# A change to a kernel

A Trainium2 kernel in raw Bass. Each change is traced through the code before it is run; then its result is given, and at the end why.

## The inputs

From the reference program:

~~~python
D_MODEL = 1024
BATCH = 1
SEQ = 1024
DEPTH = 1
HEAD_DIM = 64
N_HEADS_DIL = 8
N_HEADS_NA = 8
D_DIL = N_HEADS_DIL * HEAD_DIM
D_NA = N_HEADS_NA * HEAD_DIM
D_MIX = D_DIL + D_NA
DIL_PATTERNS = ((128, 1), (512, 4), (2048, 16))
DIL_BLOCK = 64
GRID_W = 64
NA_KH = 8
NA_KW = 16
NA_QCB = NA_KW
NA_KCB = 2 * NA_KW
D_FF = 2816
N_MOD = 9
DEEPNORM_ALPHA = (2.0 * DEPTH) ** 0.25
DEEPNORM_BETA = (8.0 * DEPTH) ** -0.25
LN_EPS = 1e-5
NEG_INF = -1e30
kernel_name = "hybrid_dilated_neighbourhood_macaron_encoder"
_drawn_inputs = setup_inputs
def setup_inputs(seed: int = 0) -> dict:
    key = jax.random.key(seed)
    ks = jax.random.split(key, 20)
    f32 = jnp.float32
    L, D = DEPTH, D_MODEL
    def nrm(k, shape, scale):
        return jax.random.normal(k, shape, f32) * scale
    x = nrm(ks[0], (BATCH, SEQ, D), 1.0)
    c = nrm(ks[1], (BATCH, D), 1.0)
    w_ada = nrm(ks[2], (L, D, N_MOD * D), D ** -0.5)
    b_ada = nrm(ks[3], (L, N_MOD * D), 0.02)
    ffn1_w_gate = nrm(ks[4], (L, D, D_FF), D ** -0.5 * DEEPNORM_BETA)
    ffn1_w_up = nrm(ks[5], (L, D, D_FF), D ** -0.5 * DEEPNORM_BETA)
    ffn1_w_down = nrm(ks[6], (L, D_FF, D), D_FF ** -0.5 * DEEPNORM_BETA)
    qk_a = nrm(ks[7], (L, D, 2 * D_DIL), D ** -0.5)
    v_a = nrm(ks[8], (L, D, D_DIL), D ** -0.5 * DEEPNORM_BETA)
    qk_b = nrm(ks[9], (L, D, 2 * D_NA), D ** -0.5)
    v_b = nrm(ks[10], (L, D, D_NA), D ** -0.5 * DEEPNORM_BETA)
    w_in = jnp.concatenate([qk_a, v_a, qk_b, v_b], axis=-1)
    rpb = nrm(ks[11], (L, N_HEADS_NA, 2 * NA_KH - 1, 2 * NA_KW - 1), 0.1)
    w_out = nrm(ks[12], (L, D_MIX, D), D_MIX ** -0.5 * DEEPNORM_BETA)
    ffn2_w_gate = nrm(ks[13], (L, D, D_FF), D ** -0.5 * DEEPNORM_BETA)
    ffn2_w_up = nrm(ks[14], (L, D, D_FF), D ** -0.5 * DEEPNORM_BETA)
    ffn2_w_down = nrm(ks[15], (L, D_FF, D), D_FF ** -0.5 * DEEPNORM_BETA)
    ln_g = 1.0 + nrm(ks[16], (L, 3, D), 0.02)
    ln_b = nrm(ks[17], (L, 3, D), 0.02)
    return {"x": x, "c": c, "w_ada": w_ada, "b_ada": b_ada,
            "ffn1_w_gate": ffn1_w_gate, "ffn1_w_up": ffn1_w_up, "ffn1_w_down": ffn1_w_down,
            "w_in": w_in, "rpb": rpb, "w_out": w_out,
            "ffn2_w_gate": ffn2_w_gate, "ffn2_w_up": ffn2_w_up, "ffn2_w_down": ffn2_w_down,
            "ln_g": ln_g, "ln_b": ln_b}
def setup_inputs(seed=0):
    import zlib
    import numpy as np
    out = dict(_drawn_inputs(seed))
    spreads = {}
    factors = {'b_ada': 8.0, 'rpb': 8.0}
    for name, (base, spread) in spreads.items():
        noise = np.random.default_rng([zlib.crc32(name.encode()), seed]).standard_normal(out[name].shape)
        drawn = base * np.exp(spread * noise) if base else spread * noise
        out[name] = __import__('jax').numpy.asarray(drawn.astype(out[name].dtype))
    for name, factor in factors.items():
        out[name] = (out[name] * factor).astype(out[name].dtype)
    return out
~~~

## The kernel

This version passes the check below. Parts that the changes do not touch are left out, as marked.

~~~python
import math
from contextlib import ExitStack
import concourse.bass as bass
import concourse.mybir as mybir
import numpy as np
F32 = mybir.dt.float32
F32R = mybir.dt.float32r
ALU = mybir.AluOpType
ACT = mybir.ActivationFunctionType
AX = mybir.AxisListType
P = 128
S = 1024
D = 1024
F = 2816
N_MOD = 9
KT = D // P
TT = S // P
NB = 512
HALVES = S // NB
# ... lines 20 to 23 left out
M_FIRST = N_MOD * D - M_LATER
ALPHA = 2.0 ** 0.25
EPS = 1e-5
HD = 64
HEADS = 8
HP = HEADS // 2
BIG = 1e30
CL = 4
CQ = P // CL
CK = S // CL
BAND = 256
BAND_W = 384
CLS_W = CK + CK - CQ
A_W = BAND_W + CLS_W
A_PAD = 2 * A_W + 256
NAT = (0, 1, TT - 2, TT - 1)
OFFS = tuple(range(HD, S - P - HD + 1, P))
A_VT = len(NAT) + len(OFFS) + 2 * CL
ROWS, COLS = 16, 64
QR, QC = 8, 16
KH, KW = 8, 16
KR, KC = 12, 32
B_K = KR * KC
CBS = COLS // QC
RBS = ROWS // QR
RC = 4
TAB_R, TAB_W = 23, 64
# ... lines 51 to 53 left out
KIND = (0, 1, 1, 2)
# ... lines 55 to 61 left out
    count = (np.abs(rel_cls) <= 64).astype(np.float64) + (rel_cls % 4 == 0)
# ... lines 63 to 65 left out
        cls = np.where(count > 0, s * 4 * np.abs(rel_cls) - np.log(np.maximum(count, 1)), BIG)
        at = (h % 2) * A_W
# ... lines 68 to 72 left out
        for cb in range(CBS):
# ... lines 74 to 85 left out
    def sb(self, name, shape, dt=F32):
        return self.stack.enter_context(self.nc.sbuf_tensor(name, shape, dt))
    def ps(self, name, shape, dt=F32):
        return self.stack.enter_context(self.nc.psum_tensor(name, shape, dt))
    def sem(self, name):
        return self.nc.alloc_semaphore(name=name)
# ... lines 92 to 95 left out
    rows = M_FIRST // P
    in_ld, w_ld = top.sem("m_in_ld"), [top.sem(f"m_w_ld{b}") for b in range(n)]
    x_ld = [top.sem(f"m_x_ld{t}") for t in range(TT)]
    b_ld, grid_ld, summed = top.sem("m_b_ld"), top.sem("m_grid_ld"), top.sem("m_summed")
# ... lines 100 to 102 left out
    zeroed, neg = top.sem("m_zeroed"), top.sem("m_neg")
# ... lines 104 to 107 left out
        grid = a.sb("m_grid", [rows, P])
# ... lines 109 to 112 left out
        raw = a.sb("m_raw", [HEADS, nr, nw])
# ... lines 114 to 210 left out
        self.count = 0
# ... lines 212 to 232 left out
        first, last = self.groups[g][0], self.groups[g][-1]
        mean, var, std, y_, a_, b_, r, nb = (self.sm[:, first:last + 1, i] for i in range(12, 20))
# ... lines 235 to 242 left out
        self.nc.scalar.activation(to, of, ACT.Identity, bias=self.sm[:, t, 19:20],
                                  scale=self.sm[:, t, 18:19]).then_inc(self.normed, 1)
class Leaving:
    ON_POOL = 2
    def __init__(self, nc, top, a, tag, acc, rows, lng, lnb, out=None):
        self.nc, self.acc, self.rows, self.lng, self.lnb, self.out = nc, acc, rows, lng, lnb, out
# ... lines 249 to 255 left out
    def store(self, sp):
        if self.out is None:
            return
        for t in range(TT):
            if t < self.ON_POOL:
                sp.wait_ge(self.shifted_p, t + 1)
            else:
                sp.wait_ge(self.shifted_v, (t + 1 if t < TT - 2 else TT) - self.ON_POOL)
            sp.dma_start(self.out[P * t:P * t + P, :], self.acc[:, t, :]).then_inc(self.stored, 16)
        sp.wait_ge(self.stored, 16 * TT)
    def affine(self, pool):
        nc, acc, rows = self.nc, self.acc, self.rows
# ... lines 268 to 287 left out
    def finish(self, dve, first=ON_POOL):
# ... lines 289 to 299 left out
def boundary_phase(nc, top, tag, acc, mod_col, ident, ut_hi, ut_lo, enter, nrm=None, store=None, prefetch=None,
                   loaded=(), split_first=None, begin=None, mods=None):
    def sem(name):
        return top.sem(f"{tag}_{name}")
    stored, scaled = sem("stored"), sem("scaled")
    ready = nrm is not None
    tr_done, hi_done, lo_done = sem("tr"), sem("hi"), sem("lo")
    mod_done = [sem("mod_v"), sem("mod_s")]
    w_hi, w_lo = sem("w_hi"), sem("w_lo")
# ... lines 309 to 311 left out
    MB = 4
# ... lines 313 to 442 left out
    def sb(self, name, shape, dt=F32):
        out = self.at(name, shape, self.end - self.base, dt)
        self.end += -(-4 * math.prod(shape[1:]) // 32) * 32
        return out
    def at(self, name, shape, offset, dt=F32):
        return self.nc.alloc_sbuf_tensor_at(name, shape, dt, offset=self.base + offset)
NU_F = 2 * PAIRS
HK = KT // 2
# ... lines 451 to 455 left out
PLAIN = 16
# ... lines 457 to 469 left out
        self.raw = m.sb(tag + "_raw", [P, 2, KT, 2 * P])
# ... lines 471 to 495 left out
        self.rows = m.at(tag + "_rows", [P, 2, D], at_h + 4 * SLOT * 6)
# ... lines 497 to 503 left out
def ffn_phase(nc, top, tag, mem, weights, j_mod, gate, resid, acc, mod_col, ident, hid, h_in, ada, lng, lnb, out,
              ready, keep):
    def sem(name):
        return top.sem(f"{tag}_{name}")
    seq = product_order()
    at = {x: PLAIN + n for n, x in enumerate(seq)}
# ... lines 510 to 514 left out
    raw, ops, sums, uh, ul, b1m, nrm = mem.raw, mem.ops, mem.sums, mem.uh, mem.ul, mem.b1m, mem.nrm
    flat = acc[:, :, :].rearrange("p t d -> p (t d)").rearrange("p (b n) -> p b n", n=NB)
# ... lines 517 to 536 left out
    tr_done, mod_done = sem("tr"), [sem("mod_v"), sem("mod_s")]
    hi0, lo0, hi_a, lo_a, hi_b, lo_b = sem("hi0"), sem("lo0"), sem("hi_a"), sem("lo_a"), sem("hi_b"), sem("lo_b")
    t_done, t_hi, t_lo = sem("t_done"), sem("t_hi"), sem("t_lo")
    s_done, w_hi, w_lo, mm = sem("s_done"), sem("w_hi"), sem("w_lo"), sem("mm")
# ... lines 541 to 547 left out
    AW = 256
# ... lines 549 to 553 left out
        a_ld, b_ld, a_st = ([sem(f"{x}{i}") for i in range(2)] for x in ("a_ld", "b_ld", "a_st"))
        a_mm, a_part, a_row = sem("a_mm"), sem("a_part"), sem("a_row")
    with ExitStack() as st:
# ... lines 557 to 561 left out
        TURN = (6, 7, 2, 5)
# ... lines 563 to 916 left out
            def out_of_banks(j, i):
                s = j % 2
                if i == 2:
                    combine(j, 0, c11, YB[s], t1_out, t_(j, 0), at[j, 2])
                if i == 3:
                    combine(j, 1, c12, ZB[s], t2_out, t_(j, 2), at[j, 3])
                if i == 7:
                    combine(j, 2, c22, XB[s], t5_out, t_(j, 1), at[j, 7])
                if i == 4 and j % 2:
                    q = j // 2
                    dve.wait_ge(mm, at[j, 4] + 1)
                    dve.wait_ge(c21_s, q)
                    dve.wait_ge(p_st[3], 16 * q)
                    nc.vector.tensor_tensor(prod(3), sil(3), ps[:, XB[s], :], ALU.mult).then_inc(pr, 1)
# ... lines 931 to 1072 left out
        def _(pe):
            def turn(y):
                if ln is not None:
                    pe.wait_ge(ln.normed, TT // 2 * (y // KT + 1))
                if y >= 4:
                    pe.wait_ge(mod_done[y % 2], (y - 4) // 2 + 1)
                k = y if y < KT else half1(y)
                for g in range(TT // 2):
                    done = nc.tensor.transpose(ps[:, TURN[y % 4], P * g:P * g + P],
                                               nrm[y // KT][:, g, P * k:P * k + P], ident[:, :])
                done.then_inc(tr_done, 1)
            def multiply(bank, o, high, low, fresh, closed):
                wh, wl = op(o)
                for k in range(HK):
                    for m, (l, r) in enumerate(((wh, high), (wh, low), (wl, high))):
                        done = nc.tensor.matmul(ps[:, bank, :], l[:, k, :], r[:, k, :],
                                                start=fresh and k == 0 and m == 0,
                                                stop=closed and k == HK - 1 and m == 2, skip_group_check=True)
                done.then_inc(mm, 1)
            def plain_product(p):
                half, kk, j, f = plain(p)
                o = p % 8
                pe.wait_ge(w_lo, o + 1)
# ... lines 1096 to 1104 left out
            def product(j, i):
                s, u = j % 2, j - 2
                pe.wait_ge(w_lo, op_at(j, i) + 1)
# ... lines 1108 to 1133 left out
            def modulate(h):
# ... lines 1135 to 1140 left out
                for j in range(4):
                    k = HK * (h % 2) + j
                    done = nc.tensor.matmul(ps[32 * j:32 * j + 1, 6 + c % 2, 0:AW], cs[:, k:k + 1], aws[h % 2][:, j, :],
                                            start=h % 2 == 0, stop=h % 2 == 1, skip_group_check=True)
                done.then_inc(a_mm, 1)
# ... lines 1146 to 1158 left out
            def bank_free(b):
                if b < 3:
                    pe.wait_ge((c21_s, c11, c12)[b], (PAIRS - 1, NU_F - 3, NU_F - 3)[b])
                elif b < 6:
                    pe.wait_ge((pr, c11, c12)[b - 3], (4 * PAIRS, NU_F - 2, NU_F - 2)[b - 3])
                else:
                    if ada is not None:
                        pe.wait_ge(a_row, ROUNDS)
            def down(n, tiles):
# ... lines 1168 to 1170 left out
                for b in [2 * t + i for t in tiles for i in range(2)]:
                    if p == 0 and g == 0:
                        bank_free(b)
                    elif p == 0:
                        pe.wait_ge(d_gated, b + 1)
                    t = b // 2
                    for c in range(2):
                        for m, (l, r) in enumerate(((mem.hdh, mem.wdh), (mem.hdh, mem.wdl), (mem.hdl, mem.wdh))):
                            done = nc.tensor.matmul(ps[:, b, :], l[n % 3][:, c, P * t:P * t + P],
# ... lines 1180 to 1182 left out
                    if n < 2 * PAIRS - LAST or n == 2 * PAIRS - 1:
                        done.then_inc(d_mm, 1)
            for n in range(2 * PAIRS - LAST):
                down(n, range(4))
            for tiles in ((0, 1), (2,), (3,)):
                for n in range(2 * PAIRS - LAST, 2 * PAIRS):
                    down(n, tiles)
def band_start(t):
    return min(max(P * t - HD, 0), S - BAND)
def value_tiles_a():
    return ([(P * n, 1) for n in NAT] + [(o, 1) for o in OFFS]
            + [(CL * P * c + r, CL) for r in range(CL) for c in range(2)])
def products(dil, half):
    out = []
    if not dil:
        for cb in range(CBS // HALVES):
            for rc in range(ROWS // RC):
                users = [(cb * RBS + rb, rc - rb) for rb in range(RBS) if 0 <= rc - rb < KR // RC]
                out.append((rc * CBS + half * CBS // HALVES + cb, users, None))
        return out
    for v, (start, step) in enumerate(value_tiles_a()):
        if step != 1:
            continue
        users = []
        for t in range(TT // HALVES):
            w0 = band_start(half * TT // HALVES + t)
            users += [(t, ch) for ch in range(BAND // P) if w0 + P * ch == start]
        if users:
            out.append((v, users, None))
    for r in range(CL):
        for c in range(CK // P):
            out.append((len(NAT) + len(OFFS) + 2 * r + c, [(t, BAND // P + c) for t in range(TT // HALVES)], r))
    return out
def load_projections(eng, raw, w_in, at, loaded):
    w_v = w_in.rearrange("(k p) n -> p k n", p=P)
    for j in range(3):
        eng.dma_start(raw[:, :, j, :], w_v[:, :, bass.ds(at + j * D // 2, P)]).then_inc(loaded, 16)
def attention_phase(nc, top, tag, w_in, w_at, w_next, y_at, ut_hi, ut_lo, scratch, ident, bias_in, tab, y_t,
                    weights, pj, begun, ahead=None):
    dil = tag == "a"
    NC = 4 if dil else 3
    W = NC * P
    HT = TT // HALVES
    NV = A_VT if dil else (ROWS // RC) * CBS
    VB = 4
# ... lines 1228 to 1332 stand in the diff
                for rr in range(QR):
                    at = (QR - 1 - rr) * TAB_W
                    pool.dma_start(runs[QC * rr:QC * rr + QC, :, 0:RUN],
                                   tab[:, 2 * p:2 * p + 2, at:at + RUN]).then_inc(r_ld, 16)
# ... lines 1337 to 1347 stand in the diff
                            m = mask[:, rb * 3 + kind].rearrange("p (r w) -> p r w", w=KC)
                            b = bias[:, i, rb * 3 + kind].rearrange("p (r w) -> p r w", w=KC)
                            nc.gpsimd.tensor_tensor(b, run, m, ALU.add).then_inc(b_ready, 1)
            if ahead is not None:
# ... lines 1352 to 1441 stand in the diff
                    of = o[:, half, :].rearrange("p (t r m) -> p t r m", r=CL, m=CQ)
# ... lines 1443 to 1547 stand in the diff
                            to = to.rearrange("p (t r m) -> p t r m", r=CL, m=CQ)[:, :, cls]
                            of = pt[:, i, :, users[0][1], CQ * cls:CQ * cls + CQ]
                        else:
                            t, ch = users[0]
                            to = to[:, P * t:P * (t + len(users))]
                            of = pt[:, i, t, ch]
                            if len(users) == 2:
# ... lines 1555 to 1586 stand in the diff
            sp.dma_start(w[:, b, :], w_out[P * b:P * b + P, :]).then_inc(loaded, 16)
        sp.dma_start(gates, gate.broadcast_to([P, D])).then_inc(loaded, 16)
    def scale(pool):
        pool.wait_ge(loaded, 48)
        for b in range(2):
            nc.gpsimd.tensor_tensor(w[:, b, :], w[:, b, :], gates, ALU.mult).then_inc(scaled, 1)
    return load, scale
def output_projection_phase(nc, top, w_out, y_t, h_t, ut_hi, ut_lo, acc, w, gates, lng, lnb):
    y_ld = [top.sem(f"o_y_ld{b}") for b in range(2)]
    w_ld = [top.sem(f"o_w_ld{b}") for b in range(2)]
    h_ld, scaled = top.sem("o_h_ld"), top.sem("o_scaled")
    y_hi, y_lo, w_hi, w_lo = top.sem("o_y_hi"), top.sem("o_y_lo"), top.sem("o_w_hi"), top.sem("o_w_lo")
    mm, out = top.sem("o_mm"), top.sem("o_out")
    NT = TT * HALVES
    BANKS = 8
    with ExitStack() as st:
        a = Parts(nc, st)
        y = a.sb("o_y", [P, 2, S])
        wh = a.sb("o_wh", [P, KT, D], F32R)
        wl = a.sb("o_wl", [P, KT, D], F32R)
        ps = a.ps("o_ps", [P, BANKS, NB])
        leaving = Leaving(nc, top, a, "o", acc, a.sb("o_rows", [P, 2, D]), lng, lnb)
        block = st.enter_context(nc.Block())
        @block.sync
        def _(sp):
            for k in range(KT):
                b = k % 2
                if k >= 2:
                    sp.wait_ge(y_lo, k - 1)
                    sp.wait_ge(w_lo, k - 1)
                    sp.dma_start(w[:, b, :], w_out[P * k:P * k + P, :]).then_inc(w_ld[b], 16)
                sp.dma_start(y[:, b, :], y_t[k]).then_inc(y_ld[b], 16)
            sp.dma_start(acc[:, :, :], h_t.rearrange("(t p) d -> p t d", p=P)).then_inc(h_ld, 16)
            leaving.load(sp)
        @block.gpsimd
        def _(pool):
            for k in range(2, KT):
                pool.wait_ge(w_ld[k % 2], 16 * (k // 2))
                nc.gpsimd.tensor_tensor(w[:, k % 2, :], w[:, k % 2, :], gates, ALU.mult).then_inc(scaled, 1)
            leaving.affine(pool)
        @block.scalar
        def _(act):
            for k in range(KT):
                if k >= 2:
                    act.wait_ge(scaled, k - 1)
                nc.scalar.copy(wh[:, k, :], w[:, k % 2, :]).then_inc(w_hi, 1)
                act.wait_ge(y_ld[k % 2], 16 * (k // 2 + 1))
                nc.scalar.copy(ut_hi[:, k, :], y[:, k % 2, :]).then_inc(y_hi, 1)
            leaving.normalise(act)
        @block.vector
        def _(dve):
            for k in range(KT):
                dve.wait_ge(w_hi, k + 1)
                nc.vector.tensor_tensor(wl[:, k, :], w[:, k % 2, :], wh[:, k, :].bitcast(F32),
                                        ALU.subtract).then_inc(w_lo, 1)
                dve.wait_ge(y_hi, k + 1)
                nc.vector.tensor_tensor(ut_lo[:, k, :], y[:, k % 2, :], ut_hi[:, k, :].bitcast(F32),
                                        ALU.subtract).then_inc(y_lo, 1)
            dve.wait_ge(h_ld, 16)
            for j in range(NT):
                cols = slice(NB * (j % 2), NB * (j % 2) + NB)
                dve.wait_ge(mm, j + 1)
                nc.vector.tensor_tensor(acc[:, j // 2, cols], ps[:, j % BANKS, :], acc[:, j // 2, cols],
                                        ALU.add).then_inc(out, 1)
# ... lines 1651 to 1658 left out
        def _(pe):
            def block_of(j, k):
                t, half = j // 2, j % 2
                for n, (l, r) in enumerate(((ut_hi, wh), (ut_hi, wl), (ut_lo, wh))):
                    last = nc.tensor.matmul(ps[:, j % BANKS, :], l[:, k, P * t:P * t + P],
                                            r[:, k, NB * half:NB * half + NB],
                                            start=(k == 0 and n == 0), stop=(k == KT - 1 and n == 2))
                if k == KT - 1:
                    last.then_inc(mm, 1)
            for k in range(KT):
                pe.wait_ge(w_lo, k + 1)
# ... lines 1670 to 1676 left out
def kernel_program(nc, x, c, w_ada, b_ada, g1, u1, d1, w_in, rpb, w_out, g2, u2, d2, ln_g, ln_b,
# ... lines 1678 to 1681 left out
    y_t = nc.dram_tensor("mixed_turned", [KT, P, S], F32, kind="Internal").ap()
# ... lines 1683 to 1687 left out
        ident = top.sb("ident", [P, P])
# ... lines 1689 to 1711 left out
            ut_hi = own.sb("ut_hi", [P, KT, S], F32R)
            ut_lo = own.sb("ut_lo", [P, KT, S], F32R)
# ... lines 1714 to 1762 left out
~~~

## The check

Each version is built for the chip and then run in the instruction-level simulator with its race detector on. The run must end, and the outputs must be finite and agree with the reference within bounds. A version can fail by a data race, a semaphore race, a deadlock, NaN or inf, wrong values, a read of memory that it has not written, or a refusal by the build. The simulator fills memory that was never written with NaN and refuses most reads of bytes that still belong to an earlier tile.

## Change 1, to the kernel above

~~~diff
--- before.py
+++ after.py
@@ -1228,105 +1228,157 @@
     NVG = -(-NV // VB)
     UN = 2 * HT
     NU = HALVES * UN
+    U = HP * NU
     NPJ = 3 * HALVES
     LAG = 3
-    PROJECTED = (2, 1, 0)
+    SPREAD = 9
+    FULL = 3 * KT
+    LAST_W = HP if w_next is not None else HP - 1
     def sem(name):
         return top.sem(f"{tag}_{name}")
-    w_ld, b_ld, w_hi, w_lo = sem("w_ld"), sem("b_ld"), sem("w_hi"), sem("w_lo")
+    w_ld, b_ld, w_hi, w_lo = [sem(f"w_ld{j}") for j in range(3)], sem("b_ld"), sem("w_hi"), sem("w_lo")
     zeroed, pj_mm, pj_v, pj_s = sem("zeroed"), sem("pj_mm"), sem("pj_v"), sem("pj_s")
     v_tr, v_out, qk, low, exped = sem("v_tr"), sem("v_out"), sem("qk"), sem("low"), sem("exped")
     rec, divided, p_tr, p_out = sem("rec"), sem("divided"), sem("p_tr"), sem("p_out")
     pv, y_out, y_st, b_ready, r_ld = sem("pv"), sem("y_out"), sem("y_st"), sem("b_ready"), sem("r_ld")
+    def outputs(p):
+        return [(j, half) for j in ((2, 1, 0) if p == 0 else (1, 0, 2)) for half in range(HALVES)]
+    def output_at(p, j, half):
+        return NPJ * p + outputs(p).index((j, half))
+    def taken(n, by_vector):
+        count = 0
+        for m in range(n + 1):
+            j, half = outputs(m // NPJ)[m % NPJ]
+            count += j == 0 or (half == 0) == by_vector
+        return count
+    def split_at(g, j):
+        return 3 * (g - 1) + ((2, 1, 0) if g == 1 else (1, 0, 2)).index(j) + 1
+    def values_due(s):
+        p, g = s // NU, s % NU - LAG - 1
+        return (p, g) if 1 <= p < HP and 0 <= g < NVG else None
+    def half_due(s):
+        h = (s - LAG) // UN - 1
+        return h if s >= LAG and (s - LAG) % UN == 0 and 0 <= h < 2 * HP else None
+    def ended_in(s):
+        p, m = s // NU, s % NU
+        if s < 0 or p + 1 >= HP:
+            return []
+        return [(p + 1, i) for i in range(NPJ) if SPREAD * m < FULL * (i + 1) <= SPREAD * (m + 1)]
+    turns = [("v", 0, g) for g in range(NVG)]
+    for s in range(U + LAG + 1):
+        if LAG <= s < U + LAG:
+            turns.append(("t", s - LAG))
+        if values_due(s):
+            turns.append(("v", *values_due(s)))
+    turn_at = {x: n for n, x in enumerate(turns)}
     with ExitStack() as st:
         a = Parts(nc, st)
         raw, wh, wl = weights
-        q = a.sb(tag + "_q", [P, 2, S])
-        kv = a.sb(tag + "_kv", [P, 2 if dil else 1, S])
+        q = a.sb(tag + "_q", [P, 2, 2, S])
+        keys = a.sb(tag + "_k", [P, 2, S])
         t_s = a.sb(tag + "_t", [P, 2, W])
         ex = a.sb(tag + "_ex", [P, 2, W])
         pn = a.sb(tag + "_pn", [P, 2, W])
         sm = a.sb(tag + "_sm", [P, 2, 4])
-        y = a.sb(tag + "_y", [P, S])
+        flat = scratch[:, :, :].rearrange("p t d -> p (t d)")
+        pt_flat = flat[:, 0:2 * HT * W].rearrange("p (h x) -> p h x", h=2)
+        pt = pt_flat.rearrange("p h (t c q) -> p h t c q", t=HT, c=NC)
+        at_v = TT * D // 2
+        vt = flat[:, at_v:at_v + NV * P].rearrange("p (v f) -> p v f", v=NV)
         if dil:
-            kc = a.sb("a_kc", [P, CL, CK])
-            bias = a.sb("a_bias", [P, A_PAD])
+            v = a.sb("a_v", [P, S])
+            kc = a.sb("a_kc", [P, 2, CL, CK])
+            bias = a.sb("a_bias", [P, 2, A_PAD])
+            y = a.sb("a_y", [P, S])[:, :]
         else:
             runs = a.sb("b_runs", [P, 2, RUN_R * TAB_W])
             mask = a.sb("b_mask", [P, RBS * 3, B_K])
             bias = a.sb("b_bias", [P, 2, RBS * 3, B_K])
-            vc = a.sb("b_vc", [P, CBS, ROWS, KC])
-        flat = scratch[:, :, :].rearrange("p t d -> p (t d)")
-        pt_flat = flat[:, 0:2 * HT * W].rearrange("p (h x) -> p h x", h=2)
-        pt = pt_flat.rearrange("p h (t c q) -> p h t c q", t=HT, c=NC)
-        vt = flat[:, TT * D // 2:TT * D // 2 + NV * P].rearrange("p (v f) -> p v f", v=NV)
+            y = flat[:, 2 * HT * W:2 * HT * W + S]
+            vc = flat[:, at_v + NV * P:at_v + NV * P + CBS * ROWS * KC].rearrange("p (b r c) -> p b r c", b=CBS, r=ROWS)
         sc = a.ps(tag + "_sc", [P, 2, NB])
         tr = a.ps(tag + "_tr", [P, 2, NB])
         o = a.ps(tag + "_o", [P, 2, NB])
         block = st.enter_context(nc.Block())
-        def project(p, j, eng):
+        def take(p, i, eng):
             on_vector = eng is nc.vector
             copy = nc.vector.tensor_copy if on_vector else nc.scalar.copy
-            i = 0 if on_vector else 1
-            for half in range(HALVES) if j == 0 else [i]:
-                eng.wait_ge(pj_mm, NPJ * p + 2 * PROJECTED.index(j) + half + 1)
-                if j == 0:
-                    rows = slice(HD * i, HD * i + HD)
-                    if dil:
-                        to = q[rows, i, NB * half:NB * half + NB].rearrange("p (t r m) -> p t r m", r=CL, m=CQ)
-                        of = pj[rows, half, :].rearrange("p (t m r) -> p t r m", r=CL, m=CQ)
-                    else:
-                        to = q[rows, i, :].rearrange("p (c b r w) -> p c b r w", c=CBS, b=RBS,
-                                                     r=QR)[:, :, half]
-                        of = pj[rows, half, :].rearrange("p (r c w) -> p c r w", r=QR, c=CBS)
-                    if on_vector:
-                        ins = nc.vector.tensor_scalar(to, of, -HD ** -0.5, None, ALU.mult)
-                    else:
-                        ins = nc.scalar.activation(to, of, ACT.Copy, scale=-HD ** -0.5)
-                elif j == 2 and not dil:
+            head = 0 if on_vector else 1
+            j, half = outputs(p)[i]
+            if j != 0 and half != head:
+                return
+            eng.wait_ge(pj_mm, NPJ * p + i + 1)
+            if j == 0:
+                rows = slice(HD * head, HD * head + HD)
+                if dil:
+                    to = q[rows, p % 2, head, NB * half:NB * half + NB].rearrange("p (t r m) -> p t r m", r=CL, m=CQ)
+                    of = pj[rows, half, :].rearrange("p (t m r) -> p t r m", r=CL, m=CQ)
+                else:
+                    to = q[rows, p % 2, head, :].rearrange("p (c b r w) -> p c b r w", c=CBS, b=RBS,
+                                                           r=QR)[:, :, half]
+                    of = pj[rows, half, :].rearrange("p (r c w) -> p c r w", r=QR, c=CBS)
+                if on_vector:
+                    ins = nc.vector.tensor_scalar(to, of, -HD ** -0.5, None, ALU.mult)
+                else:
+                    ins = nc.scalar.activation(to, of, ACT.Copy, scale=-HD ** -0.5)
+            elif j == 1:
+                if dil:
+                    m0 = CK // HALVES * half
+                    copy(kc[:, p % 2, :, m0:m0 + CK // HALVES], pj[:, half, :].rearrange("p (m r) -> p r m", r=CL))
+                ins = copy(keys[:, p % 2, NB * half:NB * half + NB], pj[:, half, :])
+            else:
+                if p >= 1:
+                    eng.wait_ge(v_tr, NVG * p)
+                if dil:
+                    ins = copy(v[:, NB * half:NB * half + NB], pj[:, half, :])
+                else:
                     for cb in range(CBS):
                         ins = copy(vc[:, cb, QR * half:QR * half + QR, :],
                                    pj[:, half, :].rearrange("p (r c) -> p r c", c=COLS)[:, :, KC0[cb]:KC0[cb] + KC])
-                else:
-                    if j == 1 and dil:
-                        m0 = CK // HALVES * half
-                        copy(kc[:, :, m0:m0 + CK // HALVES], pj[:, half, :].rearrange("p (m r) -> p r m", r=CL))
-                    ins = copy(kv[:, j - 1, NB * half:NB * half + NB], pj[:, half, :])
-                ins.then_inc(pj_v if on_vector else pj_s, 1)
-        def over_pairs(engine, pair):
-            pair(0, True, False)
-            with engine.Fori(1, HP - 1) as p:
-                pair(p, False, False)
-            pair(HP - 1, False, True)
+            ins.then_inc(pj_v if on_vector else pj_s, 1)
         @block.sync
         def _(sp):
-            def pair(p, first, last):
-                if not last or w_next is not None:
-                    if not first:
-                        sp.wait_ge(w_lo, p)
-                    load_projections(sp, raw, w_in, w_next if last else (p + 1) * P + w_at, w_ld)
-                if last and ahead is not None:
-                    sp.wait_ge(w_lo, HP - 1)
+            def load_part(g, j):
+                if g >= 2:
+                    sp.wait_ge(w_lo, split_at(g - 1, j))
+                at = w_next if g == HP else g * P + w_at
+                sp.dma_start(raw[:, :, j, :], w_in.rearrange("(k p) n -> p k n", p=P)[
+                    :, :, at + j * D // 2:at + j * D // 2 + P]).then_inc(w_ld[j], 16)
+            def load_bias(p):
+                if p >= 2:
+                    sp.wait_ge(low, NU * (p - 1))
+                sp.dma_start(bias[:, p % 2, :], bias_in[:, p, :]).then_inc(b_ld, 16)
+            def store(p):
+                sp.wait_ge(y_out, HALVES * (p + 1))
+                sp.dma_start(y_t[p + y_at], y).then_inc(y_st, 16)
+            for j in (2, 1, 0):
+                load_part(1, j)
+            if dil:
+                load_bias(0)
+                load_bias(1)
+            else:
+                sp.dma_start(mask[:, :, :], bias_in).then_inc(b_ld, 16)
+            for p in range(HP):
+                if p + 2 <= LAST_W:
+                    for j in (1, 0, 2):
+                        load_part(p + 2, j)
+                if p == HP - 1 and ahead is not None:
+                    sp.wait_ge(w_lo, split_at(LAST_W, 2))
                     ahead[0](sp)
-                if dil:
-                    if not first:
-                        sp.wait_ge(low, NU * p)
-                    sp.dma_start(bias[:, :], bias_in[:, bass.ds(p, 1), :].rearrange("p o w -> p (o w)")
-                                 ).then_inc(b_ld, 16)
-                sp.wait_ge(y_out, HALVES * (p + 1))
-                sp.dma_start(y_t[bass.ds(p + y_at, 1)].rearrange("o p s -> (o p) s"), y[:, :]
-                             ).then_inc(y_st, 16)
-            if not dil:
-                sp.dma_start(mask[:, :, :], bias_in).then_inc(b_ld, 16)
-            over_pairs(sp, pair)
+                if p >= 1:
+                    store(p - 1)
+                if dil and 2 <= p + 1 < HP:
+                    load_bias(p + 1)
+            store(HP - 1)
             sp.wait_ge(y_st, 16 * HP)
         @block.gpsimd
         def _(pool):
             for i in range(2):
-                nc.gpsimd.memset(q[HD * (1 - i):HD * (2 - i), i, :], 0.0).then_inc(zeroed, 1)
+                for par in range(2):
+                    nc.gpsimd.memset(q[HD * (1 - i):HD * (2 - i), par, i, :], 0.0).then_inc(zeroed, 1)
             if dil:
                 return
-            pool.wait_ge(zeroed, 2)
+            pool.wait_ge(zeroed, 4)
             for p in range(HP):
                 if p >= 1:
                     pool.wait_ge(b_ready, 2 * RBS * 3 * p)
@@ -1337,11 +1389,11 @@
                 pool.wait_ge(r_ld, 16 * QR * (p + 1))
                 if p == 0:
                     pool.wait_ge(b_ld, 16)
-                else:
-                    pool.wait_ge(low, NU * p)
-                for i in range(2):
+                for kind in range(3):
+                    if p >= 1:
+                        pool.wait_ge(low, NU * (p - 1) + (4, 12, 16)[kind])
                     for rb in range(RBS):
-                        for kind in range(3):
+                        for i in range(2):
                             r0, c0 = 4 - 4 * rb, QC - 8 * kind
                             run = runs[:, i, :].rearrange("p (r w) -> p r w", w=TAB_W)[
                                 :, r0:r0 + KR, c0:c0 + KC]
@@ -1352,90 +1404,106 @@
                 ahead[1](pool)
         @block.scalar
         def _(act):
-            def split(p):
-                act.wait_ge(w_ld, 48 * p)
-                act.wait_ge(pj_mm, NPJ * p)
-                nc.scalar.copy(wh[:, :, :, :], raw[:, :, :, :]).then_inc(w_hi, 1)
-            def exponential(p, m, first):
-                u, b = NU * p + m, m % 2
+            def split(g, j):
+                act.wait_ge(w_ld[j], 16 * g)
+                act.wait_ge(pj_mm, output_at(g - 1, j, 1) + 1)
+                nc.scalar.copy(wh[:, :, j, :], raw[:, :, j, :]).then_inc(w_hi, 1)
+            def exponential(u):
+                b = u % 2
                 act.wait_ge(low, u + 1)
-                if not (first and m < 2):
+                if u >= 2:
                     act.wait_ge(divided, u - 1)
                 nc.scalar.activation(ex[:, b, :], t_s[:, b, :], ACT.Exp, bias=sm[:, b, 0:1], scale=-1.0,
                                      accum_out=sm[:, b, 1:2]).then_inc(exped, 1)
-            def turned_out(p, m, first):
-                act.wait_ge(p_tr, NU * p + m + 1)
-                half, n = m // UN, m % UN
-                if n == 0 and not (first and half == 0):
-                    act.wait_ge(pv, HALVES * p + half)
-                nc.scalar.copy(pt[:, n % 2, n // 2], tr[:, n % 2, 0:W].rearrange("p (c q) -> p c q", c=NC)
-                               ).then_inc(p_out, 1)
-            def pair(p, first, last):
-                project(p, 1, act)
-                project(p, 0, act)
-                for m in range(NU + LAG):
-                    if m < NU:
-                        exponential(p, m, first)
-                    if m == UN + LAG and not (last and w_next is None):
-                        split(p + 1)
-                    if m >= LAG:
-                        turned_out(p, m - LAG, first)
-                if not last:
-                    project(p + 1, 2, act)
-            project(0, 2, act)
-            over_pairs(act, pair)
+            def turned_out(u):
+                act.wait_ge(p_tr, u + 1)
+                h, n = u // UN, u % UN
+                if n == 0 and h >= 1:
+                    act.wait_ge(pv, h)
+                nc.scalar.copy(pt[:, n % 2, n // 2],
+                               tr[:, turn_at["t", u] % 2, 0:W].rearrange("p (c q) -> p c q", c=NC)).then_inc(p_out, 1)
+            take(0, 1, act)
+            split(1, 2)
+            take(0, 3, act)
+            split(1, 1)
+            take(0, 4, act)
+            take(0, 5, act)
+            for s in range(U + LAG):
+                p, m = s // NU, s % NU
+                if s < U:
+                    exponential(s)
+                if s >= LAG:
+                    turned_out(s - LAG)
+                for g, i in ended_in(s - 1):
+                    take(g, i, act)
+                if s == 0:
+                    split(1, 0)
+                if m == 6 and p + 2 <= LAST_W:
+                    split(p + 2, 1)
+                if m == 11 and p + 2 <= LAST_W:
+                    split(p + 2, 0)
+                if m == 0 and 1 <= p and p + 1 <= LAST_W:
+                    split(p + 1, 2)
         @block.vector
         def _(dve):
-            def split(p):
-                dve.wait_ge(w_hi, p)
-                nc.vector.tensor_tensor(wl[:, :, :, :], raw[:, :, :, :], wh[:, :, :, :].bitcast(F32),
+            def split(g, j):
+                dve.wait_ge(w_hi, split_at(g, j))
+                nc.vector.tensor_tensor(wl[:, :, j, :], raw[:, :, j, :], wh[:, :, j, :].bitcast(F32),
                                         ALU.subtract).then_inc(w_lo, 1)
-            def values(p):
-                for g in range(NVG):
-                    n = min(VB, NV - VB * g)
-                    dve.wait_ge(v_tr, NVG * p + g + 1)
-                    nc.vector.tensor_copy(vt[:, VB * g:VB * g + n, :],
-                                          tr[:, g % 2, 0:P * n].rearrange("p (v f) -> p v f", v=n)
-                                          ).then_inc(v_out, 1)
-            def tile_bias(m):
+            def values(p, g):
+                n = min(VB, NV - VB * g)
+                dve.wait_ge(v_tr, NVG * p + g + 1)
+                if p >= 1:
+                    dve.wait_ge(pv, HALVES * p)
+                nc.vector.tensor_copy(vt[:, VB * g:VB * g + n, :],
+                                      tr[:, turn_at["v", p, g] % 2, 0:P * n].rearrange("p (v f) -> p v f", v=n)
+                                      ).then_inc(v_out, 1)
+            def tile_bias(u):
+                p, m = u // NU, u % NU
                 t, i = m // 2, m % 2
                 if dil:
                     band = band_start(t) - P * t + P
                     at = A_W * i + band
                     step = BAND_W + (CK - CQ) - CQ * t - band
-                    return bias[:, at:at + 2 * step].rearrange("p (a s) -> p a s", s=step)[:, :, 0:BAND]
+                    return bias[:, p % 2, at:at + 2 * step].rearrange("p (a s) -> p a s", s=step)[:, :, 0:BAND]
                 cb, rb = t // RBS, t % RBS
                 return bias[:, i, rb * 3 + KIND[cb]]
-            def step(p, m, first):
-                u, b = NU * p + m, m % 2
-                if m < NU:
-                    dve.wait_ge(qk, u + 1)
-                if m == 0 and dil:
+            def lowest(u):
+                p, m, b = u // NU, u % NU, u % 2
+                dve.wait_ge(qk, u + 1)
+                if dil and m == 0:
                     dve.wait_ge(b_ld, 16 * (p + 1))
-                if m == 0 and not dil:
-                    dve.wait_ge(b_ready, 2 * RBS * 3 * (p + 1))
-                if not (first and m < 2):
+                if not dil:
+                    t, i = m // 2, m % 2
+                    dve.wait_ge(b_ready, 12 * p + 4 * KIND[t // RBS] + 2 * (t % RBS) + i + 1)
+                if u >= 2:
                     dve.wait_ge(exped, u - 1)
-                if m < 2:
+            def step(u):
+                b = u % 2
+                if u < U:
+                    lowest(u)
+                if u < 2:
                     nc.vector.memset(sm[:, b, 3:4], 0.0)
                 else:
+                    dve.wait_ge(exped, u - 1)
                     nc.vector.reciprocal(sm[:, b, 2:3], sm[:, b, 1:2]).then_inc(rec, 1)
-                if m < NU:
+                if u < U:
                     of, to = sc[:, b, 0:W], t_s[:, b, :]
                     if dil:
                         of, to = (x.rearrange("p (a k) -> p a k", a=2) for x in (of, to))
-                    nc.vector.tensor_tensor_reduce(to, of, tile_bias(m), 1.0, 3e38, ALU.add, ALU.min,
+                    nc.vector.tensor_tensor_reduce(to, of, tile_bias(u), 1.0, 3e38, ALU.add, ALU.min,
                                                    sm[:, b, 0:1]).then_inc(low, 1)
-                if m < 2:
+                if u < 2:
                     return
                 dve.wait_ge(rec, u - 1)
-                if not (first and m < 4):
+                if u >= 4:
                     dve.wait_ge(p_tr, u - 3)
                 nc.vector.tensor_scalar(pn[:, b, :], ex[:, b, :], sm[:, b, 2:3], None,
                                         ALU.mult).then_inc(divided, 1)
-            def output(p, half, first):
-                dve.wait_ge(pv, HALVES * p + half + 1)
-                if half == 0 and not first:
+            def output(h):
+                p, half = h // HALVES, h % HALVES
+                dve.wait_ge(pv, h + 1)
+                if half == 0 and p >= 1:
                     dve.wait_ge(y_st, 16 * p)
                 if dil:
                     to = y[:, NB * half:NB * half + NB].rearrange("p (t m r) -> p t r m", r=CL, m=CQ)
@@ -1443,105 +1511,122 @@
                     ins = nc.vector.tensor_copy(to, of)
                 else:
                     n = CBS // HALVES
-                    to = y[:, :].rearrange("p (b r c w) -> p b r c w", b=RBS, r=QR, c=CBS)
+                    to = y.rearrange("p (b r c w) -> p b r c w", b=RBS, r=QR, c=CBS)
                     of = o[:, half, :].rearrange("p (c b r w) -> p c b r w", c=n, b=RBS, r=QR)
                     for c in range(n):
                         for b in range(RBS):
                             ins = nc.vector.tensor_copy(to[:, b, :, n * half + c], of[:, c, b])
                 ins.then_inc(y_out, 1)
-            def pair(p, first, last):
-                project(p, 1, dve)
-                values(p)
-                project(p, 0, dve)
-                for m in range(NU + 2):
-                    step(p, m, first)
-                    if m == UN + LAG and not (last and w_next is None):
-                        split(p + 1)
-                    if m == UN + LAG + 2:
-                        output(p, 0, first)
-                if not last:
-                    project(p + 1, 2, dve)
-                output(p, 1, first)
-            project(0, 2, dve)
-            over_pairs(dve, pair)
+            take(0, 0, dve)
+            split(1, 2)
+            take(0, 2, dve)
+            for g in range(NVG):
+                values(0, g)
+            split(1, 1)
+            take(0, 4, dve)
+            take(0, 5, dve)
+            for s in range(U + LAG + 2):
+                p, m = s // NU, s % NU
+                if s < U + 2:
+                    step(s)
+                for g, i in ended_in(s - 1):
+                    take(g, i, dve)
+                if s == 1:
+                    split(1, 0)
+                if m == 7 and p + 2 <= LAST_W:
+                    split(p + 2, 1)
+                if m == 12 and p + 2 <= LAST_W:
+                    split(p + 2, 0)
+                if m == 1 and 1 <= p and p + 1 <= LAST_W:
+                    split(p + 1, 2)
+                if values_due(s - 1):
+                    values(*values_due(s - 1))
+                if half_due(s - 1) is not None:
+                    output(half_due(s - 1))
         @block.tensor
         def _(pe):
-            def out_of_banks(p, n):
-                by_vector, by_scalar = (0, 1, 1, 2, 2, 3, 4)[n], (0, 0, 1, 1, 2, 3, 4)[n]
-                pe.wait_ge(pj_v, 4 * p + by_vector)
-                if not (isinstance(p, int) and p == 0 and by_scalar == 0):
-                    pe.wait_ge(pj_s, 4 * p + by_scalar)
-            def project(p, j, half, first=False):
-                x = 2 * PROJECTED.index(j) + half
-                if x == 0 and not first:
-                    pe.wait_ge(w_lo, p)
-                if not (first and x < 2):
-                    if x == 0:
-                        out_of_banks(p - 1, NPJ - 1)
-                    elif x > 1:
-                        out_of_banks(p, x - 1)
-                    else:
-                        out_of_banks(p - 1, NPJ)
-                for k in range(KT):
-                    for n, (l, r) in enumerate(((wh, ut_hi), (wh, ut_lo), (wl, ut_hi))):
-                        last = nc.tensor.matmul(pj[:, half, :], l[:, k, j, :],
-                                                r[:, k, NB * half:NB * half + NB],
-                                                start=(k == 0 and n == 0), stop=(k == KT - 1 and n == 2))
-                last.then_inc(pj_mm, 1)
-            def value_source(v):
+            def wait_taken(n):
+                pe.wait_ge(pj_v, taken(n, True))
+                if taken(n, False):
+                    pe.wait_ge(pj_s, taken(n, False))
+            def project(p, first, last):
+                for x in range(first, last):
+                    i, y_ = x // FULL, x % FULL
+                    j, half = outputs(p)[i]
+                    n = NPJ * p + i
+                    if y_ == 0:
+                        if p >= 1:
+                            pe.wait_ge(w_lo, split_at(p, j))
+                        if n >= 2:
+                            wait_taken(n - 2)
+                    k, m = y_ // 3, y_ % 3
+                    l, r = ((wh, ut_hi), (wh, ut_lo), (wl, ut_hi))[m]
+                    done = nc.tensor.matmul(pj[:, half, :], l[:, k, j, :], r[:, k, NB * half:NB * half + NB],
+                                            start=y_ == 0, stop=y_ == FULL - 1, skip_group_check=True)
+                    if y_ == FULL - 1:
+                        done.then_inc(pj_mm, 1)
+            def bank_free(use):
+                n = turn_at[use] - 2
+                if n < 0:
+                    return
+                if turns[n][0] == "v":
+                    pe.wait_ge(v_out, NVG * turns[n][1] + turns[n][2] + 1)
+                else:
+                    pe.wait_ge(p_out, turns[n][1] + 1)
+            def value_source(x):
                 if dil:
-                    start, step = value_tiles_a()[v]
-                    return kv[:, 1, start:start + step * (P - 1) + 1:step]
-                rc, cb = v // CBS, v % CBS
+                    start, step = value_tiles_a()[x]
+                    return v[:, start:start + step * (P - 1) + 1:step]
+                rc, cb = x // CBS, x % CBS
                 return vc[:, cb, RC * rc:RC * rc + RC, :].rearrange("p r c -> p (r c)")
-            def values(p, first):
-                out_of_banks(p, 2)
-                if not first:
-                    pe.wait_ge(p_out, NU * p)
-                for g in range(NVG):
-                    if g >= 2:
-                        pe.wait_ge(v_out, NVG * p + g - 1)
-                    for v in range(VB * g, min(VB * g + VB, NV)):
-                        at = P * (v - VB * g)
-                        last = nc.tensor.transpose(tr[:, g % 2, at:at + P], value_source(v), ident[:, :])
-                    last.then_inc(v_tr, 1)
-            def score(p, m, first):
-                u, b = NU * p + m, m % 2
+            def values(p, g):
+                if g == 0:
+                    wait_taken(output_at(p, 2, 1))
+                bank_free(("v", p, g))
+                for x in range(VB * g, min(VB * g + VB, NV)):
+                    at = P * (x - VB * g)
+                    last = nc.tensor.transpose(tr[:, turn_at["v", p, g] % 2, at:at + P], value_source(x), ident[:, :])
+                last.then_inc(v_tr, 1)
+            def score(u):
+                p, m, b = u // NU, u % NU, u % 2
                 t, i = m // 2, m % 2
-                if not (first and m < 2):
+                if m == 0:
+                    wait_taken(output_at(p, 0, 1))
+                if u >= 2:
                     pe.wait_ge(low, u - 1)
+                own = q[:, p % 2, i, :]
                 if dil:
                     w0 = band_start(t)
-                    nc.tensor.matmul(sc[:, b, 0:BAND], q[:, i, P * t:P * t + P], kv[:, 0, w0:w0 + BAND],
+                    nc.tensor.matmul(sc[:, b, 0:BAND], own[:, P * t:P * t + P], keys[:, p % 2, w0:w0 + BAND],
                                      start=True, stop=True, skip_group_check=True)
                     for r in range(CL):
                         last = nc.tensor.matmul(sc[CQ * r:CQ * r + CQ, b, BAND:BAND + CK],
-                                                q[:, i, P * t + CQ * r:P * t + CQ * r + CQ], kc[:, r, :],
+                                                own[:, P * t + CQ * r:P * t + CQ * r + CQ], kc[:, p % 2, r, :],
                                                 start=True, stop=True, skip_group_check=True)
                 else:
                     cb, rb = t // RBS, t % RBS
-                    grid = kv[:, 0, :].rearrange("p (r c) -> p r c", c=COLS)
-                    last = nc.tensor.matmul(sc[:, b, 0:W], q[:, i, P * t:P * t + P],
+                    grid = keys[:, p % 2, :].rearrange("p (r c) -> p r c", c=COLS)
+                    last = nc.tensor.matmul(sc[:, b, 0:W], own[:, P * t:P * t + P],
                                             grid[:, 4 * rb:4 * rb + KR, KC0[cb]:KC0[cb] + KC],
                                             start=True, stop=True)
                 last.then_inc(qk, 1)
-            def turn(p, m, first):
-                u, b = NU * p + m, m % 2
+            def turn(u):
+                b = u % 2
                 pe.wait_ge(divided, u + 1)
-                if m < 2:
-                    pe.wait_ge(v_out, NVG * (p + 1))
-                else:
-                    pe.wait_ge(p_out, u - 1)
+                bank_free(("t", u))
                 for c in range(NC):
-                    last = nc.tensor.transpose(tr[:, b, P * c:P * c + P], pn[:, b, P * c:P * c + P],
+                    last = nc.tensor.transpose(tr[:, turn_at["t", u] % 2, P * c:P * c + P], pn[:, b, P * c:P * c + P],
                                                ident[:, :])
                 last.then_inc(p_tr, 1)
-            def multiply(p, half, first):
-                pe.wait_ge(p_out, NU * p + UN * (half + 1))
-                if not first:
+            def multiply(h):
+                p, half = h // HALVES, h % HALVES
+                pe.wait_ge(p_out, UN * (h + 1))
+                if half == 0:
+                    pe.wait_ge(v_out, NVG * (p + 1))
+                if p >= 1:
                     pe.wait_ge(y_out, HALVES * (p - 1) + half + 1)
                 todo = products(dil, half)
-                for n, (v, users, cls) in enumerate(todo):
+                for n, (x, users, cls) in enumerate(todo):
                     for i in range(2):
                         to = o[HD * i:HD * i + HD, half, :]
                         if cls is not None:
@@ -1555,32 +1640,28 @@
                                 at, step = (t * NC + ch) * P, (NC - 1) * P
                                 of = pt_flat[:, i, at:at + 2 * step].rearrange(
                                     "p (a s) -> p a s", s=step)[:, :, 0:P]
-                        last = nc.tensor.matmul(to, vt[:, v, HD * i:HD * i + HD], of, start=(n == 0),
+                        last = nc.tensor.matmul(to, vt[:, x, HD * i:HD * i + HD], of, start=(n == 0),
                                                 stop=(n == len(todo) - 1), skip_group_check=True)
                 last.then_inc(pv, 1)
-            def pair(p, first, last):
-                for half in range(HALVES):
-                    project(p, 1, half)
-                values(p, first)
-                for half in range(HALVES):
-                    project(p, 0, half)
-                out_of_banks(p, NPJ)
-                for m in range(NU + LAG):
-                    if m < NU:
-                        score(p, m, first)
-                    if m >= LAG:
-                        turn(p, m - LAG, first)
-                    if NU - 1 <= m < NU - 1 + HALVES and not last:
-                        project(p + 1, 2, m - (NU - 1))
-                    if m - LAG == UN:
-                        multiply(p, 0, first)
-                multiply(p, 1, first)
             if begun:
                 pe.sem_inc(pj_mm, 1)
-            for half in [1] if begun else range(HALVES):
-                project(0, 2, half, True)
-            pe.wait_ge(zeroed, 2)
-            over_pairs(pe, pair)
+            project(0, FULL if begun else 0, 4 * FULL)
+            for g in range(NVG):
+                values(0, g)
+            project(0, 4 * FULL, 6 * FULL)
+            pe.wait_ge(zeroed, 4)
+            for s in range(U + LAG + 1):
+                p, m = s // NU, s % NU
+                if s < U:
+                    score(s)
+                if LAG <= s < U + LAG:
+                    turn(s - LAG)
+                if p + 1 < HP:
+                    project(p + 1, SPREAD * m, SPREAD * m + SPREAD)
+                if half_due(s) is not None:
+                    multiply(half_due(s))
+                if values_due(s):
+                    values(*values_due(s))
 def output_projection_ahead(nc, w_out, gate, w, gates, loaded, scaled):
     def load(sp):
         for b in range(2):
~~~

### Trace

1. Hunks in order. Setup: `w_ld` becomes three semaphores; schedule helpers are added (`taken`, `split_at`, `values_due`, `half_due`, `ended_in`, `turns`). Buffers: `q`, keys, `a_kc` and `a_bias` gain a pair index; for "b", `y` and `vc` move into `scratch`. `take` replaces `project` on Vector and Scalar. SP: `load_part`, `load_bias`, `store`, all unrolled. Pool: four zeroings and a kind-outermost bias loop waiting on `low`. Scalar, Vector: one loop over units `s`. PE: projections spread 9 matmuls per unit, `tr` banks chosen by `turn_at`, `multiply` and `values` at due steps.

2. Constants: HT=4, UN=8, NU=16, HP=4, U=64, NPJ=6, FULL=24, so 6·24 = 144 = 16·9, and pair p+1 is projected exactly within pair p. OFFS has 7 entries, so NV=19, NVG=5 for "a"; 16 and 4 for "b".

3. Does the scratch packing fit 8192 floats? "a": pt takes 0..4096, vt 4096..6528. "b": pt 0..3072, `y` 3072..4096, vt 4096..6144, vc 6144..8192. It ends exactly at the limit with no overlap. Growth in "a" is q 8 KiB, v 4, kc 4, bias 7.75; `q`..`y` come to about 68 KiB beside 64 for ut, 32 for scratch if F32, and 36 for weights. The remaining allocations are left out, so the total cannot be formed.

4. Splits. Scalar issues g=1 as j=2,1,0, then (2,1),(2,0) at s=6,11 and (2,2) at s=16. `split_at` numbers these 1..6, which matches. `split(2,1)` needs `pj_mm` 8; output i=1 ends at x=48, m=5, before s=6. `split(2,0)` needs 10; i=3 ends at m=10, before s=11. `split(2,2)` needs 12, reached at m=15. Vector follows one step later, and PE wants `w_lo` 4 at s=16, given at s=7. SP reloads `raw[j]` only after `w_lo` of the earlier part, and each `w_ld[j]` has one load in flight.

5. Banks of pj. `project` output n waits `wait_taken(n - 2)`, the same half. `taken(5, True)` counts i=0,2,4,5 = 4, the number of Vector `take` increments; Scalar's is 1,3,4,5 = 4. Both engines read one bank for j=0, but rows 0..63 and 64..127 are different quadrants, which the Trainium skill's PSUM page permits.

6. Can the unit loop lock? At s, PE `score(s)` needs `low` s-1; Vector step(s) needs `qk` s+1, `exped` s-1 and `p_tr` s-3, the last from PE's turn(s-4) at its step s-1. Scalar exponential(s) needs `divided` s-1, given in Vector step(s) after `low`. No cycle. The tail s=64..66 turns units 61..63, with `half_due(67)` = 7 in range of `U+LAG+1` = 68 trips.

7. Is pt overwritten too early? turned_out(8h) at s=8h+3 waits `pv` h, from multiply(h-1) at s=8(h-1)+11 = 8h+3. PE issues turn(8h) before it and needs nothing of that copy. Closed. vt: Vector's values(p,0) at s=16p+5 waits `pv` 2p, from multiply at 16p+3. v/vc are refilled after `v_tr` NVG·p. tr banks: `bank_free` looks two turns back, with the correct `v_out` or `p_out` count.

8. Double-buffered q and keys: take(p+1) writes the parity that pair p-1's scores read. Its `pj_mm` comes from later PE matmuls, and matmuls complete in program order, so those reads are finished.

9. Pool's bias: kinds complete after units 4, 12, 16, matching `(4, 12, 16)[kind]`. The order kind, rb, i matches Vector's `12 * p + 4 * KIND + 2 * rb + i + 1`. `r_ld` is awaited at its whole total.

10. Now SP's bias loads for "a": `load_bias(0)` then `load_bias(1)`. The only wait in `load_bias` is `if p >= 2`, so both DMAs are issued back to back, each `.then_inc(b_ld, 16)`, into halves 0 and 1 of `bias`. Vector at u=0 executes `dve.wait_ge(b_ld, 16 * (p + 1))` with p=0, a wait for 16. Which increments can reach 16? Both DMAs are in flight, and nothing orders load 1 after Vector's wait.

11. Does sharing a queue save it? The Trainium skill's DMA page says completion is not FIFO per issuing engine, and that two DMAs in flight on one semaphore can fill a count before the earlier has landed. So 16 can be reached from load 1's increments, wholly or in part. Then `tensor_tensor_reduce` reads `bias[:, 0]` while load 0 may still write. Removed code had one bias load per pair, gated by `sp.wait_ge(low, NU * p)`, so the second came only after the first had been consumed. The change kept one `b_ld` while splitting `w_ld` into three.

12. Do later counts have the same trouble? Load 2 is issued after `store(0)`, which needs `y_out` 2 at Vector s=20, after its wait for 32 at s=16. Load 3 follows `store(1)` with `y_out` 4 at s=36, after the wait for 48 at s=32. Those are ordered; only the first wait is ambiguous.

13. Output stores: output(2) at s=28 waits `y_st` 16; SP reaches store(0) after `w_lo` 6 at s=17 and `y_out` 2 at s=20. Output(4) at s=44 needs store(1), reached after `w_lo` 9 at s=33. Only one store is in flight at each wait.

14. Weighing: deadlock, banks and buffer reuse close. The one open fault is `b_ld`, present on every build of phase "a" and met at its first unit. Its form is a wait that increments of two unordered DMAs can meet; the data race on `bias[:, 0]` is its consequence. The forecast is a semaphore race on `b_ld`. An unseen space total is a lesser risk.

Verdict before the run: it fails with a semaphore race (chance of passing: 12 in 100).

### Result

The version failed with a semaphore race.

~~~text
SemaphoreRace: DVE (I-8067) waits for semaphore $104 a_b_ld >= 16, which can be met by SP (I-7599) (incremented it to 16) and also by SP (I-7600) (incremented it to 32): on hardware the wait may pass after either.
~~~

## Trying a fix

Steps 10 and 11 found it: DVE's wait for a_b_ld >= 16 can be met by I-7599 or I-7600, the two bias loads. The repair must order the second load's increments after the first's; an SP wait between them does so with no new semaphore.

~~~diff
--- before.py
+++ after.py
@@ -1348,4 +1348,6 @@
                 if p >= 2:
                     sp.wait_ge(low, NU * (p - 1))
+                elif p == 1:
+                    sp.wait_ge(b_ld, 16)
                 sp.dma_start(bias[:, p % 2, :], bias_in[:, p, :]).then_inc(b_ld, 16)
             def store(p):
~~~

Load 1 is issued only after load 0's 16 increments, so Vector's first wait can count only those. Loads 2 and 3 remain ordered behind Vector's waits for 32 and 48 through `y_out`. SP's wait cannot lock: load 0 and the first three weight parts are already issued, and load 0 waits for nothing. No counts or space change. The remaining risk is a fault that the first message hid, perhaps in phase "b" or in a left-out line. Chance of passing: 84 in 100.

The patched version passed the check.

The pass confirms that the wait on `b_ld` cures the race in the simulator; the patched version was not run on a chip. It gives up the overlap of the first two bias loads, and SP's later instructions also stand behind load 0. The try says that the repair "must order the second load's increments after the first's"; ordering them after Vector's wait, or one semaphore per half, would also do. No other printed place shows the slip.

## Why change 1 failed

A wait for at least a count is safe against a further increment ordered after that wait, or after the increments that it counted. Load 1 had neither order, since by the Trainium skill's DMA page completion is not FIFO per issuing engine. On a chip `tensor_tensor_reduce` could read `bias[:, 0]` before load 0 has landed. Before the change, `sp.wait_ge(low, NU * p)` kept one bias load in flight.

The trace in hindsight. The forecast was right. Step 10 decided it, by pairing the ungated `load_bias(0)` and `load_bias(1)` with the wait for 16; step 11 added the completion rule, and step 12's counts hold. The patched version passes with everything else unchanged, so the build accepts the space that step 3 left open, and the simulator bears out steps 6 to 9 on deadlock and buffer reuse. Step 3 left the space total open because allocations are left out.

To carry over. When a single buffer becomes a double buffer and its first two loads are issued together, check that each half has its own completion semaphore, or that a wait for the first load's count cannot be met by the second.
